# A change to a kernel

A Trainium2 kernel in raw Bass. Each change is traced through the code before it is run; then its result is given, and at the end why.

## The inputs

From the reference program:

~~~python
D_MODEL = 1024
BATCH = 1
SEQ = 512
DEPTH = 1
CTX_LEN = 256
GRID_W = 64
D_MIX = D_MODEL
D_ATTN = D_MIX // 2
D_CONV = D_MIX - D_ATTN
HEAD_DIM = 64
N_Q_HEADS = D_ATTN // HEAD_DIM
N_KV_HEADS = 2
GROUP = N_Q_HEADS // N_KV_HEADS
ROPE_AXIS_DIM = HEAD_DIM // 2
ROPE_THETA = 10000.0
Q_BLOCK = 128
CONV_WIDTH = 31
CONV_PAD = (CONV_WIDTH - 1) // 2
EPS = 1e-6
Q_LO, Q_HI = 0, D_ATTN
K_LO, K_HI = Q_HI, Q_HI + N_KV_HEADS * HEAD_DIM
V_LO, V_HI = K_HI, K_HI + N_KV_HEADS * HEAD_DIM
ZA_LO, ZA_HI = V_HI, V_HI + D_ATTN
GLU_LO, GLU_HI = ZA_HI, ZA_HI + 2 * D_CONV
ZC_LO, ZC_HI = GLU_HI, GLU_HI + D_CONV
D_IN = ZC_HI
N_MIXERS = 2
MIX_WIDTH = 3 * D_MODEL // 4
MEM_WIDTH = D_MODEL - MIX_WIDTH
MEM_HEADS = 4
MEM_HEAD_DIM = MEM_WIDTH // MEM_HEADS
MEM_TOKENS = 256
RWKV_HEADS = MIX_WIDTH // HEAD_DIM
DECAY_LORA = 64
ICLR_LORA = 64
GATE_LORA = 128
RWKV_COLS = 3 * MIX_WIDTH + DECAY_LORA + ICLR_LORA + GATE_LORA
RWKV_IN = RWKV_COLS + MEM_WIDTH
D_FF = 4 * D_MODEL
def setup_inputs(seed=0):
    out = dict(first_inputs(seed))
    for name, value in second_inputs(seed + 1).items():
        if name != "x":
            out[name + "_2"] = value
    return out
def setup_inputs(seed=0):
    import zlib
    import numpy as np
    out = dict(_drawn_inputs(seed))
    spreads = {}
    factors = {'ctx': 3.117,
     'b_mod': 2.964,
     'q_norm_w': 8.0,
     'k_norm_w': 8.0,
     'conv_b': 7.034,
     'conv_ln_w': 3.613,
     'conv_ln_b': 8.0,
     'b_pw': 5.864,
     'mem_norm_g_2': 8.0,
     'mem_q_norm_g_2': 8.0,
     'mem_k_norm_g_2': 8.0,
     'rw_w2_2': 4.837,
     'rw_a0_2': 3.578,
     'rw_k_k_2': 11.239,
     'rw_lnx_g_2': 11.696,
     'rw_lnx_b_2': 55.264,
     'norm_ffn_g_2': 3.637,
     'rw_r_k_2': 3.107}
    for name, (base, spread) in spreads.items():
        noise = np.random.default_rng([zlib.crc32(name.encode()), seed]).standard_normal(out[name].shape)
        drawn = base * np.exp(spread * noise) if base else spread * noise
        out[name] = jnp.asarray(drawn.astype(out[name].dtype))
    for name, factor in factors.items():
        out[name] = (out[name] * factor).astype(out[name].dtype)
    return out
~~~

## The kernel

This version passes the check below. Parts that the changes do not touch are left out, as marked.

~~~python
from contextlib import ExitStack
import numpy as np
import concourse.bass as bass
from concourse import mybir
F32 = mybir.dt.float32
F32R = mybir.dt.float32r
ALU = mybir.AluOpType
ACT = mybir.ActivationFunctionType
AX = mybir.AxisListType.X
P = 128
D = 1024
DK = D // P
# ... lines 13 to 23 left out
NP = 6
C = 64
NC = S // C
G = 4
PARITIES = 2
HEADS = 2
LEVELS = (2, 4, 8, 16, 32)
# ... lines 31 to 46 left out
MU_CHAIN = 2 * len(LEVELS)
ROTATE_7 = -1
TURN_LAG, VALUE_LAG = 2, 3
PROBS, TURNED = 2 * VALUE_LAG, 4
# ... lines 51 to 69 left out
TAB = [("cos", S), ("sin", S), ("reset", S), ("rot", P), ("heads", P), ("ones", P), ("ident", P),
       ("eye", C), ("before", C), ("upto", C), ("m1", C), ("m1t", C)] + [(f"m{b}", C) for b in LEVELS]
# ... lines 72 to 77 left out
BLOCKS = (["kmem0", "kmem1"]
# ... lines 79 to 88 left out
BLOCK_AT = {n: i for i, n in enumerate(BLOCKS)}
# ... lines 90 to 92 left out
SPLIT_AT = {n: i for i, n in enumerate(SPLIT)}
# ... lines 94 to 97 left out
BEFORE = [max((a for a in range(b) if SLOT[a] == SLOT[b]), default=None) for b in range(len(BLOCKS))]
OUT_ORDER = (4, 5, 6, 7, 0, 1, 2, 3)
CAT_ORDER = (0, 1, 2, 3, 4, 6, 7, 5)
BESIDE_CHAIN = [[("k", 2, 4)], [("k", 4, 6)], [("k", 6, DK)], [("r", 0, 2)], [("r", 2, 5)], [("r", 5, DK)]]
CHAIN = range(1, NC - 1)
assert len(BESIDE_CHAIN) == len(CHAIN) and MU_CHAIN + len(CHAIN) + 4 == MUNITS + MAHEAD + 1
def beside_chain(p, x):
    return f"{x}_{p + 2}" if p + 2 < NP else {"k": "qm0", "r": "qm1"}[x]
def beside_level(p, b):
    last = {LEVELS[0]: ["gm"], LEVELS[1]: ["gv"], LEVELS[3]: ["gg"]}.get(b, []) if p else []
    following = {LEVELS[1]: ["v"], LEVELS[3]: ["bon"]}.get(b, []) if p + 1 < NP else []
    return [f"{x}_{p - 1}" for x in last] + [f"{x}_{p + 1}" for x in following]
QZ_BLOCKS = [f"q{j}" for j in range(NQ)] + [f"zc{i}" for i in range(CK)] + [f"za{j}" for j in range(NQ)]
def psum_order():
    o = [(n, 1, None) for n in ("mem_sum", "ctx_sum", "kmem0", "kmem1", "hs0", "hs1")]
    rotation = [None]
    def add(*names):
        o.extend((n, 1, rotation[0]) for n in names)
    add("shift_lo", "shift_hi", "x_sum", "scale_lo", "scale_hi", "shift_t", "scale_t", "vmem")
    for i in range(CK):
        add(f"a{i}", f"g{i}")
    add("kx", "kc", "hs2", "rot0", "hs3", "vx", "v_lo")
    for n, x in enumerate(QZ_BLOCKS):
        add(x)
        if n == 0:
            add("v_hi")
        elif n <= NQ:
            add(f"hs{3 + n}", f"rot{n}")
    add("gate_lo", "gate_hi")
    for u in range(STEPS + VALUE_LAG):
        if u < STEPS:
            for h in range(2):
                o.append((f"s{u}_{h}", 2, 2 * h))
        t, v = u - TURN_LAG, u - VALUE_LAG
        for h in range(2):
            if 0 <= t < STEPS:
                for x in range(2):
                    o.append((f"pt{t}_{h}_{x}", 1, 4 + x))
            if h == 0 and v >= 0 and v % QT == 0:
                o.append((f"o{v // QT}", 1, 6))
        if u in BESIDE_ATTENTION:
            o.append((BESIDE_ATTENTION[u], 1, 7))
    add(*(f"out{m}" for m in range(DK)), "h1_sum", "wdad", "gd")
    side = [0]
    def aside(*names):
        for n in names:
            o.append((n, 1, side_banks[0][side[0] % len(side_banks[0])]))
            side[0] += 1
    side_banks = [(4, 5)]
    def memory_unit(i):
        if i < MUNITS:
            aside(f"e{i}")
        if 0 <= i - MAHEAD < MUNITS:
            aside(f"et{i - MAHEAD}")
        v = i - MAHEAD - 1
        if v >= 0 and v % 8 == 0:
            o.append((f"mo{v // 8}", 1, 7))
    add(*(f"{x}_0" for x in "kwArv"), "kks_0", "bon_0", *(f"{x}_1" for x in "wAkr"), "kks_1")
    for p in range(NP):
# ... lines 157 to 164 stand in the diff
            aside(*beside_level(p, b))
            if final:
                memory_unit(2 * n)
            if b == LEVELS[2]:
                aside(f"mv_{p}")
            if b != LEVELS[-1]:
                o.extend((f"x{b}_{p}_{h}", 2, (first + 2 * h + 2) % 4) for h in range(HEADS))
            else:
                o.extend((f"xf_{p}_{h}", 1, 2 + h) for h in range(HEADS))
            if final:
                memory_unit(2 * n + 1)
        o.extend((f"wu_{p}_{h}", 1, h) for h in range(HEADS))
        if p + 2 < NP:
            aside(f"w_{p + 2}", f"A_{p + 2}")
        if not final:
            aside(beside_chain(p, "k"))
        o.append((f"gr_{p}", 2, 2))
        o.append((f"f_{p}", 2, 0))
        o.append((f"yu_{p}", 2, 4 if final else 6))
        if final:
            side_banks[0] = (6, 3)
        for n in CHAIN:
            o.append((f"h_{p}_{n}", 1, n % 2))
            if n == CHAIN[0]:
                o.append((f"yh_{p}", 1, 2))
            if n == G and p == NP - 2:
                aside("hs8")
            aside(*(beside_chain(p, x) for x, lo, hi in BESIDE_CHAIN[n - 1] if lo == 0 and not final))
            if final:
                memory_unit(MU_CHAIN + n - 1)
        if p + 2 < NP:
            aside(f"kks_{p + 2}")
        elif not final:
            aside("hs9")
    for n, x in enumerate(("gm", "gv", "gg")):
        memory_unit(MU_CHAIN + len(CHAIN) + n)
        o.append((f"{x}_{NP - 1}", 1, n % 2))
    memory_unit(MU_CHAIN + len(CHAIN) + 3)
    rotation[0] = None
    add(*(f"mix{m}" for m in range(DK)), "h2_sum")
    for h in range(HALVES):
        add(*(f"up{m}" for m in range(h * FH_TILES, (h + 1) * FH_TILES)), *(f"down{h}_{m}" for m in range(DK)))
    return o
def tiles(name):
    kind = name.split("_")[0]
    if kind in ("nf", "na", "ka", "gr", "f", "yu") or kind.startswith("x") and kind[1:].isdigit():
        return 4
    if kind in ("xf", "mv", "wu", "h", "yh") and name.count("_") >= 1 or kind.startswith("y") and kind[1:].isdigit():
        return 2
    return 2 if kind.startswith("o") and kind[1:].isdigit() else 1
def psum_plan():
    last, fulls, frees, at, plan = [None] * 8, [0] * 8, [0] * 8, 0, {}
    for name, n, pinned in psum_order():
        here = at % 8 if pinned is None else at % 8 % 7 if pinned == ROTATE_7 else pinned
        fulls[here] += tiles(name)
        frees[here] += 1
        before = []
        for b in range(here, here + n):
            if last[b] is not None and last[b] not in before:
                before.append(last[b])
            last[b] = name
        assert name not in plan, name
        plan[name] = (here, n, fulls[here], frees[here], before)
# ... lines 228 to 235 left out
def build(nc, small, tables, xT, ctxT, memT, weights, saved, outT):
    plan = psum_plan()
    with ExitStack() as ctx:
# ... lines 239 to 300 left out
        B = [region(at + i * S, NC, C) for i in range(2)]; at += 2 * S
        KD = [region(at + i * S, NC, C) for i in range(2)]; at += 2 * S
        AR = [region(at, 2, NC, C)]; at += 2 * S
        AV, KKN = region(at, S), region(at + S, S); at += 2 * S
        AR.append(region(at, 2, NC, C)); at += 2 * S
# ... lines 306 to 308 left out
        H = region(at, NC, C); at += S
        BV = [BV0, TB[:, TAT["cos"][0]:TAT["cos"][0] + S]]
        half = at
        TM, TAM, WU = (region(half + i * 2 * S, G, HEADS, 2 * C) for i in range(3))
# ... lines 313 to 315 left out
        NT, Y, TK, TV, MAK, MRK = (region(at + i * S, NC, C) for i in range(6)); at += 6 * S
        GT, RP, FB = (region(at + i * S, NC, C) for i in range(3)); at += 3 * S
        def heads_first(x):
            return x.rearrange("p (h c) t -> p h c t", h=HEADS)
        def pairs_first(x):
            return x.rearrange("p (c h) t -> p c h t", h=HEADS)
        XT, XN = (heads_first(XX[:, i, :].rearrange("p (n t) -> p n t", t=C)) for i in range(2))
        NT, Y, MAK, MRK = map(heads_first, (NT, Y, MAK, MRK))
        TK, TV = map(pairs_first, (TK, TV))
# ... lines 325 to 354 left out
        def mask(name, *times):
            m = tab(name)
            for _ in times:
                m = m[:, None]
            return m.to_broadcast([P, *times, C])
        def rows(half):
            return slice(half * DH, (half + 1) * DH)
        def by_head(name):
            return bank(name).rearrange("p (h c k t) -> p h c k t", h=HEADS, c=G, k=2)
        def flipped(name):
            return bank(name).rearrange("p (h k c t) -> p h k c t", h=HEADS, k=2, c=G)
# ... lines 366 to 415 left out
        def is_full(name):
            return full[plan[name][0]], plan[name][2]
# ... lines 418 to 432 left out
        def free_inc(ins, name):
            ins.then_inc(free[plan[name][0]], 1)
# ... lines 435 to 441 left out
        for n, (name, frees, _) in enumerate(sigmoids):
# ... lines 443 to 447 left out
        head_at = {name: n for n, (name, _) in enumerate(heads)}
        block = ctx.enter_context(nc.Block())
        @block.sync
        def _(sp):
# ... lines 452 to 456 left out
            for b, name in enumerate(BLOCKS):
# ... lines 458 to 469 left out
                if BEFORE[b] is not None:
                    before = last_product(BLOCKS[BEFORE[b]])
                    if before in SPLIT_AT and BLOCKS[BEFORE[b]] not in ("k", "v"):
                        sp.wait_ge(w_low, SPLIT_AT[before] + 1)
                    elif before is None:
                        mod_seen += 1
                        sp.wait_ge(mod_block_used, mod_seen)
                    else:
                        sp.wait_ge(*is_full(before))
# ... lines 479 to 496 left out
        def _(pe):
            order = iter(psum_order())
            def take(name, w=None, rows=slice(0, P)):
                assert next(order)[0] == name, name
                for before in plan[name][4]:
                    pe.wait_ge(*is_free(before))
# ... lines 503 to 522 left out
            def split_product(block_name, out, high, low, order=range(DK), first=True, last=True, each=None):
# ... lines 524 to 526 left out
                for n, k in enumerate(order):
# ... lines 528 to 607 left out
            for n, x in enumerate(QZ_BLOCKS):
# ... lines 609 to 615 left out
                elif n <= NQ:
# ... lines 617 to 729 left out
            def low_rank(p):
                pe.wait_ge(low_used, 1)
                for h, x in enumerate("wA"):
# ... lines 733 to 753 left out
            QH = [(q, h) for q in range(PARITIES) for h in range(HEADS)]
            def flipped_products(p):
                a, b = AR[p % 2][:, 0], B[p % 2]
                take(f"nf_{p}")
                out = flipped(f"nf_{p}")
                for k, (x, y) in enumerate(((b, a), (a, b))):
                    for c in range(G):
                        for q, h in QH:
                            ins = pe.matmul(out[rows(1 - q), h, k, c, :], x[rows(h), 2 * c + q, :],
                                            y[rows(h), 2 * c + q, :], start=True, stop=True)
                            if (k, c) == (1, G - 1):
                                full_inc(ins, f"nf_{p}")
            def key_products(name, p, x):
                take(name)
                out = by_head(name)
# ... lines 769 to 774 left out
            def times_inverse(name, h):
                out = take(name, G * C).rearrange("p (c t) -> p c t", c=G)
# ... lines 777 to 782 left out
            def inverse_update(name, h):
                take(name)
                out = bank(name).rearrange("p (k c t) -> p k c t", k=2, t=C)
# ... lines 786 to 796 left out
            def last_update(name, h):
                out = take(name, G * C).rearrange("p (c t) -> p c t", c=G)
# ... lines 799 to 804 left out
            def masked_values(p):
                pe.wait_ge(*is_free(f"ka_{p}"))
                pe.wait_ge(*is_free(f"tv_{p}"))
                out = take(f"mv_{p}").rearrange("p (h c t) -> p h c t", h=HEADS, c=G)
                for c in range(G):
                    for h in range(HEADS):
                        for q in range(PARITIES):
                            ins = pe.matmul(out[rows(q), h, c, :], MAK[rows(q), h, c, :], TV[rows(q), c, h, :],
                                            start=True, stop=True)
                            if (c, h) == (G - 1, HEADS - 1):
# ... lines 815 to 823 left out
            def transitions(p):
                take(f"gr_{p}")
                out = by_parity(f"gr_{p}").rearrange("p q (c n) -> p q c n", c=G)
                for c in range(G):
                    for q, h in QH:
                        ins = pe.matmul(out[rows(h), q, c, :], WU[rows(q), c, h, 0:C], TM[rows(q), c, h, :],
# ... lines 830 to 832 left out
            def two_terms(name, first, second):
                take(name)
                out = by_parity(name)
                for c in range(G):
                    for n, (x, y) in enumerate((first, second)):
                        for q, h in QH:
                            ins = pe.matmul(out[rows(h), q, c * C:(c + 1) * C], x(q, c, h), y(q, c, h),
# ... lines 840 to 844 left out
            def from_state(p, n):
                for h in range(HEADS):
                    ins = pe.matmul(yh[rows(h), n * C:(n + 1) * C], state(n)[rows(h)], RP[rows(h), n, :],
# ... lines 848 to 850 left out
            def next_state(p, n):
                out = take(f"h_{p}_{n}", C)
                for h in range(HEADS):
# ... lines 854 to 865 left out
            for p in range(NP):
# ... lines 867 to 869 left out
                key_products(f"na_{p}", p, B[p % 2])
                pe.wait_ge(kd_ready, p + 1)
                key_products(f"ka_{p}", p, KD[p % 2])
                v3 = V0.rearrange("p (c t) -> p c t", c=NC)
                for x, src in (("ta", AR[p % 2][:, 0]), ("tb", B[p % 2]), ("tk", KD[p % 2]), ("tv", v3)):
                    if x == "tv":
# ... lines 876 to 878 left out
                for b in LEVELS:
                    for h in range(HEADS):
# ... lines 881 to 885 left out
                    if p and b == LEVELS[0]:
                        gn_mean(p - 1)
                    if p and b == LEVELS[1]:
                        gn_square(p - 1)
                    if p and b == LEVELS[3]:
                        gate_low_rank(p - 1)
                    if p + 1 < NP and b == LEVELS[1]:
                        project_part(f"v_{p + 1}", 0, DK // 2)
                    if p + 1 < NP and b == LEVELS[3]:
                        bonus_sum(p + 1)
                    if p == NP - 1:
                        memory_unit(2 * LEVELS.index(b))
                    if b == LEVELS[2]:
                        masked_values(p)
                    for h in range(HEADS):
                        pe.wait_ge(*is_free(f"y{b}_{p}_{h}"))
                        if b != LEVELS[-1]:
# ... lines 903 to 905 left out
                        if p + 1 < NP and b == LEVELS[1] and h == 0:
                            project_part(f"v_{p + 1}", DK // 2, DK)
                    if p == NP - 1:
                        memory_unit(2 * LEVELS.index(b) + 1)
                    prev = b
                for h in range(HEADS):
# ... lines 912 to 919 left out
                for h in range(HEADS):
                    pe.wait_ge(*is_free(f"wu_{p}_{h}"))
                pe.wait_ge(*is_free(f"tb_{p}"))
                pe.wait_ge(*is_free(f"na_{p}"))
# ... lines 924 to 926 left out
                two_terms(f"f_{p}", (lambda q, c, h: TM[rows(q), c, h, 0:C], lambda q, c, h: WU[rows(q), c, h, C:2 * C]),
                          (lambda q, c, h: TK[rows(q), c, h, :], lambda q, c, h: TV[rows(q), c, h, :]))
                two_terms(f"yu_{p}", (lambda q, c, h: WU[rows(q), c, h, C:2 * C], lambda q, c, h: TM[rows(q), c, h, C:2 * C]),
                          (lambda q, c, h: TV[rows(q), c, h, :], lambda q, c, h: MRK[rows(q), h, c, :]))
# ... lines 931 to 954 left out
                elif p + 1 < NP:
                    head_sums(9)
            for n, step in enumerate((gn_mean, gn_square, gate_low_rank)):
# ... lines 958 to 985 left out
        def _(act):
# ... lines 987 to 991 left out
            def rms(name, out, w, scale, eps, done):
                act.wait_ge(*is_full(name))
                free_inc(act.activation(out, bank(name, w), ACT.Ln, bias=eps, scale=scale), name)
# ... lines 995 to 1013 left out
            def head_squares(name, w=S, weight=None, rot_before=None):
# ... lines 1015 to 1017 left out
                if weight is not None:
                    if rot_before is not None:
                        act.wait_ge(*is_free(rot_before))
                    free_inc(act.activation(QW[:, 0:w], bank(name, w), ACT.Copy, scale=weight), name)
# ... lines 1022 to 1026 left out
            def copy_out(name, out, w=None, src=None):
                act.wait_ge(*is_full(name))
                free_inc(act.activation(out, bank(name, w) if src is None else src, ACT.Copy), name)
# ... lines 1030 to 1047 left out
            def modulation_rows(g, rows):
                for i, h in enumerate(("lo", "hi")):
                    act.wait_ge(*is_full(f"{g}_{h}"))
                    free_inc(act.activation(rows[0:2, i * S:(i + 1) * S], bank(f"{g}_{h}", S, slice(0, 2)),
# ... lines 1052 to 1055 left out
            def weights_high(q):
# ... lines 1057 to 1059 left out
                elif group(q) == 0:
                    act.wait_ge(*is_full("x_sum"))
                elif group(q) == 1:
                    act.wait_ge(*is_full("cvar"))
                elif group(q) == 2:
# ... lines 1065 to 1076 left out
            for n, x in enumerate(IN_BLOCKS):
# ... lines 1078 to 1098 left out
            def exp_scores(i, out, name, w):
                free_inc(act.activation(out, bank(name, w), ACT.Exp,
# ... lines 1101 to 1104 left out
            for u in range(STEPS + TURN_LAG):
                for h in range(2):
                    i = 2 * u + h
                    if u < STEPS:
                        act.wait_ge(negmax, i + 1)
                        if i >= PROBS:
                            before = i - PROBS
                            act.wait_ge(*is_full(f"pt{before // 2}_{before % 2}_1"))
# ... lines 1113 to 1129 left out
                    for n in (u - 11, u - 10):
                        sigmoid_end(f"conv{n}")
            weights_high(SPLIT_AT["out0"])
            weights_high(SPLIT_AT["out0"] + 1)
            for k in OUT_ORDER:
                act.wait_ge(*is_free(f"o{k}" if k < NQ else f"pw{k - NQ}"))
                act.activation(OUTH[:, k, :], CAT[:, k, :], ACT.Copy).then_inc(out_high, 1)
            for m in range(DK):
                if m + 2 < DK:
                    weights_high(SPLIT_AT["out0"] + m + 2)
                act.wait_ge(*is_free(f"out{m}"))
                act.activation(SQ1[:, m, :], X[:, m, :], ACT.Square).then_inc(res_squares, 1)
            weights_high(SPLIT_AT["wdad"])
            weights_high(SPLIT_AT["gd"])
            rms("h1_sum", RS[:, 0, :], S, 1.0 / D, EPS, rstd)
            act.wait_ge(x_saved, 16 * DK)
            for k in range(DK):
                act.wait_ge(normed, 3 + DK + k)
                act.activation(UHX[:, k, :], U[:, k, :], ACT.Copy).then_inc(u_high, 1)
            def shift_start(name, n, out):
                act.wait_ge(*is_full(name))
                act.activation(out, bank(name), ACT.Copy, scale=MU1[:, n:n + 1]).then_inc(partial, 1)
                if group(SPLIT_AT[name] + 2) == 2:
                    weights_high(SPLIT_AT[name] + 2)
            act.wait_ge(consts_ready, 1)
            shift_start("wdad", MU_WDAD, T1)
            shift_start("gd", MU_GD, T2)
            act.wait_ge(*is_free("wdad"))
            sigmoid("wd", T1[0:DH, :], scale=-2.0, rows=slice(0, DH))
            act.wait_ge(*is_free("gd"))
            sigmoid("gd_sig", T2, out=SGD)
            def memory_unit(i):
                if i < MUNITS:
                    act.wait_ge(negmax, 2 * STEPS + i + 1)
                    if i > MAHEAD:
                        act.wait_ge(*is_full(f"et{i - MAHEAD - 1}"))
                    exp_scores(i, MPR[:, i % (MAHEAD + 1), :], f"e{i}", SM)
                if 0 <= i - MAHEAD < MUNITS:
                    copy_out(f"et{i - MAHEAD}", MPT[:, (i - MAHEAD) % 2, :], SM)
            def values_out(p):
                copy_out(f"yu_{p}", CAT[:, p, :].rearrange("p (c q t) -> p q c t", c=G, q=PARITIES),
                         src=by_parity(f"yu_{p}")[:, :, 0:G * C].rearrange("p q (c t) -> p q c t", c=G))
            def pair_inputs(p):
                if p:
                    act.wait_ge(ab_ready, p)
                    act.wait_ge(r_ready, p)
                for i, (x, out) in enumerate((("w", EL), ("A", AV))):
                    act.wait_ge(*is_full(f"{x}_{p}"))
                    sigmoid(f"{x}_{p}", bank(f"{x}_{p}"), out=out, bias=NEG[:, i * NP + p:i * NP + p + 1])
                if p >= 2:
                    values_out(p - 2)
                shift_start(f"k_{p}", MU_PAIR + 3 * p, K0)
                act.wait_ge(scan_done, p + 1)
                act.activation(T1, T1, ACT.Exp, scale=-DECAY)
                link(act.activation(EL, LG, ACT.Exp, scale=-DECAY))
                act.activation(LG, LG, ACT.Exp, scale=DECAY).then_inc(exps_done, 1)
                act.wait_ge(*is_free(f"k_{p}"))
                if p:
# ... lines 1188 to 1193 stand in the diff
                               bias=float(0.5 * np.log(KK_SCALE))).then_inc(kk_rs, 1)
            def pair_values(p):
                if p:
                    act.wait_ge(*is_full(f"tv_{p - 1}"))
                    act.wait_ge(*is_free(f"bon_{p - 1}"))
                shift_start(f"v_{p}", MU_PAIR + 3 * p + 2, V0)
            def gn_squares(p):
                act.wait_ge(*is_free(f"gm_{p}"))
                act.activation(HS[:, 1, :], CAT[:, p, :], ACT.Square).then_inc(gn_sq, 1)
# ... lines 1203 to 1215 stand in the diff
                                 src=bank(f"mv_{p}").rearrange("p (h c t) -> p c h t", c=G, h=HEADS))
                    if p and b == LEVELS[0]:
                        gn_squares(p - 1)
                    if p and b == LEVELS[1]:
                        gn_rstd(p - 1)
                    if p == NP - 1:
                        memory_unit(2 * LEVELS.index(b))
                        memory_unit(2 * LEVELS.index(b) + 1)
                    if p + 1 < NP and b == LEVELS[1]:
                        pair_values(p + 1)
                for h in range(HEADS):
                    copy_out(f"wu_{p}_{h}", WU[:, :, h, :], src=bank(f"wu_{p}_{h}").rearrange("p (c n) -> p c n", c=G))
                if p + 2 < NP:
                    pair_inputs(p + 2)
                else:
                    values_out(p)
                if p == NP - 2:
                    head_norm("qm0")
                    head_norm("qm1")
            def mixed_high(k):
                act.activation(CATH[:, k, :], CAT[:, k, :], ACT.Copy).then_inc(cat_high, 1)
            act.wait_ge(*is_free(f"gr_{NP - 2}"))
            for n in range(len(CHAIN)):
                memory_unit(MU_CHAIN + n)
                if n < NP - 1:
                    act.wait_ge(*is_free(f"gg_{n}"))
                    mixed_high(n)
            weights_high(SPLIT_AT["mix0"])
            memory_unit(MU_CHAIN + len(CHAIN))
            gn_squares(NP - 1)
            memory_unit(MU_CHAIN + len(CHAIN) + 1)
            gn_rstd(NP - 1)
            memory_unit(MU_CHAIN + len(CHAIN) + 2)
            for j in range(2):
                act.wait_ge(*is_free(f"mo{j}"))
                mixed_high(NP + j)
            act.wait_ge(*is_free(f"gg_{NP - 1}"))
            mixed_high(CAT_ORDER[-1])
            for q in range(SPLIT_AT["mix0"], len(SPLIT)):
                name = SPLIT[q - 1]
                if name.startswith("mix"):
                    m = int(name[3:])
                    act.wait_ge(*is_free(name))
                    act.activation(SQ2[:, m, :], X[:, m, :], ACT.Square).then_inc(res_squares, 1)
                    if m == DK - 1:
                        rms("h2_sum", RS[:, 1, :], S, 1.0 / D, EPS, rstd)
                        for k in range(DK):
                            act.wait_ge(normed, 3 + 2 * DK + k)
                            act.activation(UH[:, k, :], U[:, k, :], ACT.Copy).then_inc(u_high, 1)
                if name.startswith("up"):
                    m = int(name[2:])
                    t = m % FH_TILES
                    act.wait_ge(*is_full(name))
                    free_inc(act.activation(FS[:, t, :], bank(name), ACT.Relu), name)
                    act.wait_ge(*is_free(name))
                    act.activation(FS[:, t, :], FS[:, t, :], ACT.Square).then_inc(h_relu, 1)
                    act.wait_ge(h_relu, m + 1)
                    act.activation(FH[:, t, :], FS[:, t, :], ACT.Copy).then_inc(h_high, 1)
# ... lines 1274 to 1276 left out
        def _(vec):
# ... lines 1278 to 1295 left out
            def add_squares(tiles, m, ready):
# ... lines 1297 to 1299 left out
                ins = vec.tensor_tensor(tiles[:, 0, :], tiles[:, 0, :], tiles[:, m, :], ALU.add)
# ... lines 1301 to 1321 left out
            for i in range(2):
                vec.wait_ge(head_rs, i + 1)
                free_inc(scaled_product(KMEM[:, i, :], bank(f"kmem{i}", SM), col("mkn"), HR[:, i, 0:SM]), f"kmem{i}")
# ... lines 1325 to 1327 left out
            for k in range(DK):
                ins = vec.tensor_tensor(U[:, k, :], X[:, k, :], RS[:, 0, :], ALU.mult)
            link(ins)
            def modulation_columns(g, i, bias):
                vec.wait_ge(*is_full(f"{g}_t"))
                b = cols(bias, 0, DK)[:, :, None].to_broadcast([P, DK, 2])
                free_inc(vec.tensor_tensor(MOD[:, i], bank(f"{g}_t", 2 * DK).rearrange("p (k w) -> p k w", k=DK),
# ... lines 1335 to 1363 left out
            def glu(i):
# ... lines 1365 to 1367 left out
                free_inc(vec.tensor_tensor(GLU[:, i, PAD:PAD + S], bank(f"a{i}"), s, ALU.mult), f"a{i}")
            def convolve(i, lo, hi):
                vec.wait_ge(*is_free(f"a{i}"))
                sums = (CV[:, i, :], CT)
                for t in range(lo, hi):
# ... lines 1373 to 1380 left out
                    elif t == 1:
# ... lines 1382 to 1389 left out
            def rotary(n, rs):
                link(vec.tensor_tensor(T1, QW[:], tab("cos"), ALU.mult))
                vec.wait_ge(*is_full(f"rot{n}"))
                free_inc(vec.tensor_tensor(T2, bank(f"rot{n}"), tab("sin"), ALU.mult), f"rot{n}")
# ... lines 1394 to 1402 left out
            for n, x in enumerate(IN_BLOCKS):
# ... lines 1404 to 1407 left out
                if x == "k":
# ... lines 1409 to 1413 left out
                    free_inc(scaled_product(KTT[:, 0:SC], bank("kc", SC), col("kn"), HR[:, 1, 0:SC]), "kc")
                if n > SPLIT_AT["q0"] and n <= SPLIT_AT["q0"] + NQ:
                    queries(int(IN_BLOCKS[n - 1][1]))
                if x[0] == "z":
# ... lines 1418 to 1420 left out
                    free_inc(vec.tensor_tensor(out[:, int(x[2]), :], bank(x), s, ALU.mult), x)
# ... lines 1422 to 1448 left out
            def gated_heads(j):
                vec.wait_ge(*is_full(f"o{j}"))
                free_inc(vec.tensor_tensor(CAT[:, j, :], bank(f"o{j}"), ZA[:, j, :], ALU.mult), f"o{j}")
            vec.wait_ge(*is_free("za3"))
            for u in range(STEPS + VALUE_LAG):
                if u >= QT + VALUE_LAG and (u - VALUE_LAG) % QT == 0:
                    gated_heads((u - VALUE_LAG) // QT - 1)
                if 15 <= u < 15 + CK:
                    n = u - 15
                    vec.wait_ge(*is_full(f"pw{n}"))
                    free_inc(scaled_product(CAT[:, NQ + n, :], bank(f"pw{n}"), col("b_pw", n), ZC[:, n, :], ALU.add),
                             f"pw{n}")
                if u == 7:
# ... lines 1462 to 1464 left out
                    free_inc(ins, "cmean")
# ... lines 1466 to 1489 left out
            for n, k in enumerate(OUT_ORDER):
# ... lines 1491 to 1495 left out
            for m in range(DK):
# ... lines 1497 to 1499 left out
                free_inc(scaled_sum(X[:, m, :], bank(f"out{m}"), MOD[:, 2, m, 0:1], X[:, m, :]), f"out{m}")
# ... lines 1501 to 1516 left out
            free_inc(shift_end("wdad", 1, MU_WDAD, T1), "wdad")
# ... lines 1518 to 1520 left out
            free_inc(shift_end("gd", 2, MU_GD, T2), "gd")
# ... lines 1522 to 1526 left out
            def memory_queries(i):
                vec.wait_ge(head_rs, 9 + i)
                free_inc(scaled_product(QM[:, i, :], bank(f"qm{i}"), col("mqn"), HR[:, i, :]), f"qm{i}")
            def memory_heads(j):
                vec.wait_ge(*is_full(f"mo{j}"))
                free_inc(vec.tensor_copy(CAT[:, NP + j, :], bank(f"mo{j}")), f"mo{j}")
# ... lines 1533 to 1539 left out
            def pair_input(p, x):
                i = "krv".index(x)
                free_inc(shift_end(f"{x}_{p}", 3 + 3 * p + i, MU_PAIR + 3 * p + i, (K0, R0, V0)[i]), f"{x}_{p}")
            def weights_after(p, x):
                if group(SPLIT_AT[f"{x}_{p}"] + 2) == 2:
                    weights_low(SPLIT_AT[f"{x}_{p}"] + 2)
# ... lines 1546 to 1553 left out
            def changed_key(p):
                vec.wait_ge(sig_out, sig_at[f"A_{p}"][0] + 1)
                link(vec.tensor_scalar(QW[:], AV, col("k_a", p), KA1[:, p:p + 1], ALU.mult, ALU.add))
                vec.wait_ge(*is_free(f"k_{p}"))
                link(vec.tensor_tensor(QW[:], QW[:], K0, ALU.mult))
                vec.wait_ge(*is_free(f"r_{p}"))
                scaled_product(T2, R0, col("r_k", p), QW[:]).then_inc(bonus_in, 1)
            def least_norm(p):
                vec.wait_ge(*is_full(f"kks_{p}"))
                free_inc(vec.tensor_scalar(HR[:, 0, :], bank(f"kks_{p}"), KK_LEAST, None, ALU.max), f"kks_{p}")
            def bonus(p):
# ... lines 1565 to 1568 left out
                free_inc(vec.tensor_tensor(BV[p % 2], bank(f"bon_{p}"), V0, ALU.mult), f"bon_{p}")
            def decayed_r(p):
                vec.wait_ge(exps_done, p + 1)
                vec.tensor_copy(ELC[p % 2], EL[:, C - 1:S:C])
                if p >= 2:
                    vec.wait_ge(*is_full(f"ka_{p - 2}"))
                vec.tensor_tensor(AR[p % 2][:, 1], chunks(R0), chunks(EL), ALU.mult).then_inc(r_ready, 1)
            def unit_key(p):
                vec.wait_ge(kk_rs, p + 1)
                scaled_product(KKN, K0, col("k_k", p), HR[:, 0, :]).then_inc(key_step, 1)
            def decayed_a(p):
                vec.wait_ge(key_step, 3 * p + 1)
                if p >= 2:
                    vec.wait_ge(*is_full(f"ta_{p - 2}"))
                vec.scalar_tensor_tensor(out=AR[p % 2][:, 0], in0=chunks(KKN), scalar=-1.0, in1=chunks(T1),
                                         op0=ALU.mult, op1=ALU.mult).then_inc(key_step, 1)
            def decayed_b(p):
                vec.wait_ge(key_step, 3 * p + 2)
                vec.tensor_tensor(KKN, KKN, AV, ALU.mult).then_inc(key_step, 1)
                vec.wait_ge(key_step, 3 * p + 3)
                if p >= 2:
                    vec.wait_ge(*is_full(f"tb_{p - 2}"))
                vec.tensor_tensor(B[p % 2], chunks(KKN), chunks(LG), ALU.mult).then_inc(ab_ready, 1)
            def gn_centre(p):
                vec.wait_ge(*is_full(f"gm_{p}"))
                free_inc(scaled_sum(CAT[:, p, :], bank(f"gm_{p}"), -1.0 / DH, CAT[:, p, :]), f"gm_{p}")
            def gn_finish(p):
                o = CAT[:, p, :]
                vec.wait_ge(gn_rs, p + 1)
                link(scaled_product(o, o, col("lnx_g", p), HR[:, 1, :]))
                scaled_sum(o, o, col("lnx_b", p), BV[p % 2], ALU.add).then_inc(gn_done, 1)
            def gate(p):
                o = CAT[:, p, :]
                vec.wait_ge(gn_done, p + 1)
                vec.wait_ge(*is_full(f"gg_{p}"))
                free_inc(vec.tensor_tensor(o, bank(f"gg_{p}"), o, ALU.mult), f"gg_{p}")
            def mixed_low(n):
                k = CAT_ORDER[n]
                vec.wait_ge(cat_high, n + 1)
                vec.tensor_tensor(CATL[:, k, :], CAT[:, k, :], CATH[:, k, :].bitcast(F32), ALU.subtract
                                  ).then_inc(cat_low, 1)
            for p in range(2):
                denominator(f"w_{p}")
                denominator(f"A_{p}")
                running_sums(p)
                for x in "kr":
                    pair_input(p, x)
                    weights_after(p, x)
                changed_key(p)
                least_norm(p)
                if p == 0:
                    pair_input(0, "v")
                    weights_after(0, "v")
                    bonus(0)
                    decayed_r(0)
                    unit_key(0)
                    decayed_a(0)
                    decayed_b(0)
                else:
                    decayed_r(1)
            for p in range(NP):
                vec.wait_ge(*is_full(f"nf_{p}"))
                vec.tensor_tensor(NT, flipped(f"nf_{p}")[:, :, 0], mask("before", HEADS, G), ALU.mult)
                free_inc(vec.tensor_tensor(XN, flipped(f"nf_{p}")[:, :, 1], mask("m1", HEADS, G), ALU.mult), f"nf_{p}")
                vec.wait_ge(*is_full(f"na_{p}"))
                link(vec.tensor_tensor(XT, by_head(f"na_{p}")[:, :, :, 0], mask("m1t", HEADS, G), ALU.mult))
                x3 = XX.rearrange("p k (n t) -> p (k n) t", t=C)
                vec.tensor_tensor(x3, x3, mask("eye", 2 * NC), ALU.add).then_inc(x_first, 1)
# ... lines 1637 to 1646 stand in the diff
                        vec.wait_ge(*is_full(name))
                        free_inc(vec.tensor_tensor(Y[:, h], bank(name, G * C).rearrange("p (c t) -> p c t", c=G),
# ... lines 1649 to 1658 stand in the diff
                        decayed_b(p + 1)
                    for h in range(HEADS):
                        if b != LEVELS[-1]:
                            name = f"x{b}_{p}_{h}"
                            vec.wait_ge(*is_full(name))
                            new, old = (y[:, at:at + 2 * (S - b)].rearrange("p (k n) -> p k n", k=2)[:, :, 0:G * C]
                                        .rearrange("p k (n two b) -> p k n two b", two=2, b=b)[:, :, :, 0, :]
                                        for y, at in ((bank_on(name), b), (work, XX_AT + h * G * C + b)))
                        else:
                            name = f"xf_{p}_{h}"
                            vec.wait_ge(*is_full(name))
                            new, old = (y.rearrange("p (n two b) -> p n two b", two=2, b=b)[:, :, 1, :]
                                        for y in (bank(name, G * C), XX[:, 0, h * G * C:(h + 1) * G * C]))
                        free_inc(vec.tensor_tensor(old, new, old, ALU.add), name)
                    if p and b == LEVELS[2]:
                        gn_finish(p - 1)
                    if p and b == LEVELS[3]:
                        gate(p - 1)
# ... lines 1677 to 1690 stand in the diff
                vec.wait_ge(*is_full(f"f_{p}"))
                elc = ELC[p % 2].rearrange("p (c q) -> p q c", q=PARITIES)[:, :, :, None].to_broadcast([P, PARITIES, G, C])
                free_inc(vec.tensor_tensor(by_pair(FB), by_parity(f"f_{p}")[:, :, 0:G * C].rearrange(
                    "p q (c t) -> p q c t", c=G), elc, ALU.mult), f"f_{p}")
                free_inc(vec.tensor_tensor(by_pair(RP), gr[:, :, :, C:2 * C], by_pair(AR[p % 2][:, 1]),
                                           ALU.add), f"gr_{p}")
                for n in CHAIN:
                    name = f"h_{p}_{n}"
                    vec.wait_ge(*is_full(name))
                    free_inc(scaled_sum(H[:, n + 1, :], bank(name, C), ELC[p % 2][:, n:n + 1], FB[:, n, :]), name)
                    if p == NP - 1:
                        memory_unit(MU_CHAIN + n - 1)
                    if p == NP - 2 and n == G:
                        memory_queries(0)
                    if p + 2 < NP:
                        if n == 1:
                            denominator(f"w_{p + 2}")
                        if n == 2:
                            denominator(f"A_{p + 2}")
                        if n == 3:
                            running_sums(p + 2)
                        if n == 4:
                            pair_input(p + 2, "k")
                        if n == 5:
                            weights_after(p + 2, "k")
                if p + 2 < NP:
                    pair_input(p + 2, "r")
                vec.wait_ge(*is_free(f"yu_{p}"))
# ... lines 1719 to 1729 stand in the diff
            gn_centre(NP - 1)
            for n in range(3):
                mixed_low(n)
            weights_low(SPLIT_AT["mix0"])
            gn_finish(NP - 1)
            gate(NP - 1)
            memory_heads(1)
            for n in range(3, DK - 1):
                mixed_low(n)
            mixed_low(DK - 1)
            vec.wait_ge(x_in, 32)
            for q in range(SPLIT_AT["mix0"], len(SPLIT) + 1):
                name = SPLIT[q - 1]
                if name.startswith("mix"):
                    m = int(name[3:])
                    vec.wait_ge(*is_full(name))
                    free_inc(vec.tensor_tensor(X[:, m, :], bank(name), X[:, m, :], ALU.add), name)
                    if m > 1:
                        add_squares(SQ2, m - 1, (res_squares, DK + m))
                    if m == DK - 1:
                        add_squares(SQ2, m, (res_squares, DK + m + 1))
                        normalise(5, 1, "g_ffn", lambda k: normed_low(2, k))
                if name.startswith("up"):
                    m = int(name[2:])
                    t = m % FH_TILES
                    vec.wait_ge(h_high, m + 1)
                    vec.tensor_tensor(FL[:, t, :], FS[:, t, :], FH[:, t, :].bitcast(F32), ALU.subtract
                                      ).then_inc(h_low, 1)
                if name.endswith(f"_{DOWN_BLOCKS - 1}"):
                    product = name.rsplit("_", 1)[0]
                    m = int(product.split("_")[1])
                    vec.wait_ge(*is_full(product))
                    free_inc(vec.tensor_tensor(X[:, m, :], bank(product), X[:, m, :], ALU.add), product)
                if q + 1 < len(SPLIT):
                    weights_low(q + 1)
def tables_of_shapes():
    t = {}
    tok = np.arange(S)
    dim = np.arange(P) % DH
    half = DH // 2
    freq = (10000.0 ** (-(np.arange(0, half, 2, dtype=np.float32)) / np.float32(half))).astype(np.float32)
    pos = np.where((dim < half)[:, None], (tok // GRID_W)[None, :], (tok % GRID_W)[None, :]).astype(np.float32)
    ang = pos * freq[dim % (half // 2)][:, None]
    t["cos"], t["sin"] = np.cos(ang), np.sin(ang)
    t["reset"] = np.broadcast_to((tok % C != 0).astype(np.float32), (P, S))
    rot = np.zeros((P, P), np.float32)
    for d in range(P):
        if d % half < half // 2:
            rot[d + half // 2, d] = -1.0
            rot[d, d + half // 2] = 1.0
    t["rot"] = rot
    r, c = np.arange(P)[:, None], np.arange(P)[None, :]
    t["heads"] = r // DH == c // DH
    t["ones"] = np.ones((P, P))
    t["ident"] = r == c
    r, c = np.arange(P)[:, None] % C, np.arange(C)[None, :]
    t["eye"] = r == c
    t["before"] = r < c
    t["upto"] = r <= c
# ... lines 1789 to 1791 left out
    for b in LEVELS:
# ... lines 1793 to 1799 left out
def kernel(**inputs):
# ... lines 1801 to 1814 left out
    def block(name):
# ... lines 1816 to 1820 left out
        for i, g in enumerate(("shift", "scale", "gate")):
# ... lines 1822 to 1874 left out
    vec = {
        "norm_w": columns(a["norm_w"][0]), "b_shift": columns(b_mod[0:D]), "b_scale": columns(b_mod[D:2 * D]),
        "b_gate": columns(b_mod[2 * D:]), "qn": columns(two([a["q_norm_w"][0]] * 2)),
        "kn": columns(two([a["k_norm_w"][0]] * 2)), "conv_b": columns(a["conv_b"][0]),
        "ln_w": columns(a["conv_ln_w"][0]), "ln_b": columns(a["conv_ln_b"][0]), "b_pw": columns(a["b_pw"][0]),
        "conv_w": conv_w.T.reshape(CK, P, TAPS).transpose(1, 0, 2).reshape(P, -1),
# ... lines 1881 to 1901 left out
~~~

## The check

Each version is built for the chip and then run in the instruction-level simulator with its race detector on. The run must end, and the outputs must be finite and agree with the reference within bounds. A version can fail by a data race, a semaphore race, a deadlock, NaN or inf, wrong values, a read of memory that it has not written, or a refusal by the build. The simulator fills memory that was never written with NaN and refuses most reads of bytes that still belong to an earlier tile.

## Change 1, to the kernel above

~~~diff
--- before.py
+++ after.py
@@ -157,8 +157,8 @@
         final = p == NP - 1
         if final:
             side_banks[0] = (4, 5, 6)
-        o.extend([(f"nf_{p}", 2, 0), (f"na_{p}", 2, 2), (f"ka_{p}", 2, 4)])
-        o.extend((f"{x}_{p}", 1, n) for n, x in enumerate(("ta", "tb", "tk", "tv")))
+        o.extend([(f"nf_{p}", 2, 0), (f"na_{p}", 2, 2), (f"ka_{p}", 2, 6)])
+        o.extend((f"{x}_{p}", 1, n) for n, x in zip((0, 1, 4, 5), ("ta", "tb", "tk", "tv")))
         for n, b in enumerate(LEVELS):
             first = n % 2 * 2
             o.extend((f"y{b}_{p}_{h}", 1, first + h) for h in range(HEADS))
@@ -1188,6 +1188,7 @@
                     act.wait_ge(*is_full(f"kks_{p - 1}"))
                 act.activation(HS[:, 0, :], K0, ACT.Square, scale=col("k_k", p)).then_inc(kk_sq, 1)
                 shift_start(f"r_{p}", MU_PAIR + 3 * p + 1, R0)
+            def key_norm(p):
                 act.wait_ge(*is_free(f"kks_{p}"))
                 link(act.activation(HR[:, 0, :], HR[:, 0, :], ACT.Ln, scale=KK_SCALE))
                 act.activation(HR[:, 0, :], HR[:, 0, :], ACT.Exp, scale=-0.5,
@@ -1203,13 +1204,17 @@
             def gn_rstd(p):
                 rms(f"gv_{p}", HR[:, 1, :], S, 1.0 / DH, GN_EPS, gn_rs)
             pair_inputs(0)
+            key_norm(0)
             pair_values(0)
             pair_inputs(1)
+            key_norm(1)
             for p in range(NP):
                 if p:
                     act.wait_ge(*is_full(f"yu_{p - 1}"))
                 for x, out in (("ta", TAM[:, :, :, 0:C]), ("tb", TM[:, :, :, 0:C]), ("tk", TK), ("tv", TV)):
                     copy_out(f"{x}_{p}", out, src=bank(f"{x}_{p}").rearrange("p (c h t) -> p c h t", c=G, h=HEADS))
+                if p and p + 1 < NP:
+                    key_norm(p + 1)
                 for b in LEVELS:
                     if b == LEVELS[3]:
                         copy_out(f"mv_{p}", TAM[:, :, :, C:2 * C],
@@ -1637,10 +1642,7 @@
                 free_inc(vec.tensor_tensor(TM[:, :, :, C:2 * C].rearrange("p c h t -> p h c t"),
                                            by_head(f"na_{p}")[:, :, :, 1], mask("upto", HEADS, G), ALU.mult),
                          f"na_{p}")
-                vec.wait_ge(*is_full(f"ka_{p}"))
-                vec.tensor_tensor(MAK, by_head(f"ka_{p}")[:, :, :, 0], mask("before", HEADS, G), ALU.mult)
-                free_inc(vec.tensor_tensor(MRK, by_head(f"ka_{p}")[:, :, :, 1], mask("upto", HEADS, G), ALU.mult),
-                         f"ka_{p}")
+                late = p + 1 if p and p + 1 < NP else None
                 for b in LEVELS:
                     for h in range(HEADS):
                         name = f"y{b}_{p}_{h}"
@@ -1649,10 +1651,19 @@
                                                    mask(f"m{b}", G), ALU.mult), name)
                     if p and b == LEVELS[0]:
                         gn_centre(p - 1)
+                    if b == LEVELS[0 if p == NP - 1 else 1]:
+                        vec.wait_ge(*is_full(f"ka_{p}"))
+                        vec.tensor_tensor(MAK, by_head(f"ka_{p}")[:, :, :, 0], mask("before", HEADS, G), ALU.mult)
+                        free_inc(vec.tensor_tensor(MRK, by_head(f"ka_{p}")[:, :, :, 1], mask("upto", HEADS, G),
+                                                   ALU.mult), f"ka_{p}")
                     if p == NP - 1:
                         memory_unit(2 * LEVELS.index(b))
                     if p + 1 < NP and b == LEVELS[1]:
                         decayed_a(p + 1)
+                        if late:
+                            changed_key(late)
+                            decayed_r(late)
+                            weights_after(late, "r")
                     if p + 1 < NP and b == LEVELS[2]:
                         pair_input(p + 1, "v")
                     if p + 1 < NP and b == LEVELS[3]:
@@ -1677,14 +1688,14 @@
                     if p == NP - 1:
                         memory_unit(2 * LEVELS.index(b) + 1)
                     if p + 1 < NP:
-                        if b == LEVELS[2]:
-                            weights_after(p + 1, "v")
                         if b == LEVELS[0]:
                             unit_key(p + 1)
                         if b == LEVELS[3]:
                             bonus(p + 1)
                 def by_pair(x):
                     return x.rearrange("p (c q) t -> p q c t", q=PARITIES)
+                if p + 1 < NP:
+                    weights_after(p + 1, "v")
                 vec.wait_ge(*is_full(f"gr_{p}"))
                 gr = by_parity(f"gr_{p}").rearrange("p q (c n) -> p q c n", c=G)
                 vec.tensor_tensor(by_pair(GT), gr[:, :, :, 0:C], mask("eye", PARITIES, G), ALU.add).then_inc(gt_ready, 1)
@@ -1719,11 +1730,7 @@
                 vec.wait_ge(*is_full(f"yh_{p}"))
                 free_inc(vec.tensor_tensor(CAT[:, p, :], bank(f"yh_{p}"), CAT[:, p, :], ALU.add), f"yh_{p}")
                 if p + 2 < NP:
-                    weights_after(p + 2, "r")
-                if p + 2 < NP:
-                    changed_key(p + 2)
                     least_norm(p + 2)
-                    decayed_r(p + 2)
                 elif p + 1 < NP:
                     memory_queries(1)
             memory_unit(MU_CHAIN + len(CHAIN))
~~~

### Trace

1. The hunks in order.
 - PSUM plan: `ka_p` moves from banks 4-5 to 6-7. `tk`, `tv` move from banks 2, 3 to 4, 5; `ta`, `tb` stay on 0, 1.
 - ScalarE: the tail of `pair_inputs` (wait on `kks_p` free, Ln and Exp on `HR[:, 0, :]`, `kk_rs`) becomes `key_norm(p)`. It is called after `pair_inputs(0)` and `pair_inputs(1)`, and for p+1 after the four copies of pair p, p = 1..4.
 - VectorE: the `ka_p` reads into MAK, MRK move into the level loop, at level 4 (level 2 in the last pair), after the Y products.
 - VectorE: `changed_key`, `decayed_r`, `weights_after(.., "r")` for pair p+1 move from the end of pair p-1 to level 4 of pair p, p = 1..4.
 - VectorE: `weights_after(p+1, "v")` moves from level 8 to after the levels.
 - VectorE: at the end of the pair only `least_norm(p+2)` stays.

2. Plan banks. `take` waits for the former owner of each bank. TensorE's visible order is nf, na, ka, then the transposes, and the plan gives the same order, so `assert next(order)[0] == name` holds. `ka_p` on 6-7 must wait for earlier owners there: `yu_{p-1}` is `(…, 2, 4 if final else 6)`, so `yu_{p-1}` for p-1 < 5 holds 6-7. ScalarE frees that by `values_out(p-1)`. For p = 0, 6-7 come from the rotation of `add`, whose owners are among k, w, A, r, v, kks, bon.

3. Question: is `values_out(p-1)` ahead of what needs `ka_p`? For p-1 <= 3, `values_out(p-1)` runs inside `pair_inputs(p+1)`, at the end of ScalarE's trip p-1 (`pair_inputs(p + 2)` with that trip's p). It stands after sigmoids on `w_{p+1}`, `A_{p+1}`. Then the same call does `shift_start(k_{p+1})`, `scan_done`, `kk_sq`, `shift_start(r_{p+1})`. None of these is behind `ka_p` on TensorE if k and r run beside the chain of p-1. For p-1 = 4, `values_out(4)` is direct. This closes.

4. The transposes. `tk`, `tv` on 4, 5. Side banks before the last pair are (4, 5), and the last pair uses (4, 5, 6) from its start. Owners left on 4, 5 at trip p are side tiles such as `k_{p+1}`, `r_{p+1}`, `kks_{p+1}` (aside at the end of trip p-1). The new edge is that `tk_p`, `tv_p` must wait for the last side tiles on 4 and 5.

5. Count the side tiles. In trip p-1 < 4 the order near the end is `w_{p+1}`, `A_{p+1}`, `k_{p+1}`, the chain's `r_{p+1}`, `kks_{p+1}`. The last two are `r` and `kks`, on 4 and 5 in some order; w, A, k lie under them. So `tk_p`/`tv_p` wait for `r_{p+1}` and `kks_{p+1}` free. `r` is freed by VectorE's `pair_input(p+1, "r")`, after the chain of trip p-1. `kks` is freed by `least_norm(p+1)`, at the end of that trip. Both precede trip p on VectorE, and neither needs `tk_p`. In the old plan `ka` held 4-5 and had the same wait.

6. Does `kks_{p+1}` itself get made? TensorE needs ScalarE's `kk_sq`, in `pair_inputs(p+1)`, which stays ahead of `key_norm`. There the line `act.wait_ge(*is_full(f"kks_{p - 1}"))` is kept. `kks_{p+1}`'s product does not need `key_norm`. `least_norm(p+1)` waits for `kks` full and writes `HR[:, 0, :]`. Former readers of `HR[:, 0]` are `unit_key(p)` on VectorE, at level 2 of trip p-1, behind which `least_norm(p+1)` stands in queue on the same engine. `unit_key` is followed by `decayed_a` waiting `key_step >= 3p+1`, so it has completed. ScalarE's `key_norm(p)` precedes it through `kk_rs`.

7. `key_norm(p+1)` on ScalarE in trip p is after the copies of `ta..tv`. It needs `kks_{p+1}` free: done at the end of VectorE's trip p-1. Its result `kk_rs` (value p+2) is wanted by `unit_key(p+1)` at the close of level 2 in trip p. ScalarE's copies need TensorE's transposes, which need `tb`, `tk` inputs: `AR`, `B[p%2]`, `KD[p%2]`, none from pair p+1. No cycle. For p = 0 `key_norm(1)` comes before the loop, and needs `least_norm(1)`, in VectorE's preamble. Range: calls cover 0, 1, 2..5; `kk_rs` is raised in order.

8. HR sharing: `gn_rstd` writes `HR[:, 1, :]`; other rows, so disjoint from row 0. The `head_norm("qm0")` calls in ScalarE trip 4 come after `key_norm(5)` in trip 4; `unit_key(5)` reads row 0 at level 2 of VectorE's trip 4. Which rows head_norm writes is partly unprinted, `HR[:, i, :]` from `memory_queries`; its order against that read is as before, since `qm` sums follow later chain work.

9. `changed_key(late)` moved. It uses QW, reads AV, K0, R0, writes T2, raises `bonus_in`. `late` = p+1 = 2..5; the removed calls were p+2 = 2..5: same set, values in the same order. Waits: `A` sigmoid out, `k`, `r` free, all by trip p-1. Who else touches T2, AV, QW, K0, R0 between? `decayed_b(p+1)` reads AV, `KKN *= AV`, at level 16 and after; `unit_key(p+1)` reads K0, earlier. Next `pair_inputs(p+2)` writes EL, AV, K0 at the end of ScalarE's trip p, behind `ab_ready >= p+2` and `r_ready >= p+2`. With its own argument q = p+2 the wait is `ab_ready, q`, `r_ready, q`: that demands decayed_r of pairs 0..q-1, including p+1. This closes AV, EL, and R0's read by `decayed_r`. `changed_key(p+1)` stands ahead of `decayed_r(p+1)` on VectorE; its last op raises `bonus_in` only, but `bonus_sum` on TensorE, then `bonus` in VectorE's trip p before `decayed_b`'s successors, follow it.

10. `bonus_in` consumers. TensorE's `bonus_sum(p + 1)` is at level 16 in trip p; its T2 is now written at level 4 of that trip. TensorE's order before that: at level 8 `masked_values`, before which `is_free(ka_p)`: VectorE gives it at level 4 before `changed_key`. No cycle. T2 is overwritten by whom else? From `h1_sum` on, ScalarE writes T2 only in `shift_start("gd")`. VectorE's unseen `running_sums`, `denominator` bodies are for later pairs at the chain, after `bonus(p+1)` waited for `bon`.

11. `decayed_r(late)` writes `AR[q%2][:, 1]` and `ELC[q%2]`, q = p+1. It waits for `ka_{p-1}` full, a product before, long done. ELC of parity (p+1)%2 was read in trip p-1's chain, ahead in VectorE's queue. Does anything read them before trip p+1? `key_products(ka_{p+1})`, `na_{p+1}`, `kd_ready` in the key path; the producer of KD is unprinted ScalarE/GpSimd work. RP in trip p-1 reads `AR[(p-1)%2][:, 1]` and frees `gr_{p-1}`; TensorE waits for that before `yh_{p-1}`, and VectorE waits for `yh_{p-1}` full at the end of that trip: safe. The wait `exps_done >= q+1` is raised in `pair_inputs(q)` in trip p-1. EL, LG remain until `pair_inputs(p+2)`, gated.

12. MAK, MRK late. MAK readers: `masked_values(p)` at level 8, waits `ka_p` free. MRK reader: `yu_p`, later on TensorE after that wait. WAR: MAK in trip p overwrites what `masked_values(p-1)` read; that product's completion is observed through `wu`/`gr` of trip p-1, and `yu_{p-1}` reads MRK, completed by `vec.wait_ge(*is_free(f"yu_{p}"))` at trip end. Closed.

13. `ka_p` holds 6-7 until level 4. Who else wants 6-7 in that span? For non-final p, side banks are (4, 5), and `yu_p` comes later. In the final trip side banks are (4, 5, 6) and `mo` takes 7. Side tiles there: `gm_4`, `e0`, `e1`.. At level 2: `aside(gm_4)`, `memory_unit(0)`: e0, `memory_unit(1)`: e1. Third of these lands on bank 6 somewhere, waiting for `ka_5` free. `side[0] % 3` decides; `gm_4` itself may be on 6. VectorE at level 2: Y products for both heads, `gn_centre(4)` which waits `gm_4` full, and only then the `ka_5` reads.

14. So evaluate `side[0]`. It starts at 0. Preamble uses `add`, no aside. Trip 0 (p=0): levels: level 4 `v_1`, level 16 `bon_1`, level 8 `mv_0`: 3. Then `w_2`,`A_2`: 5; `beside_chain(0,"k")`: 6; chain: entries with lo == 0: `("k",2,4)` no, `("r",0,2)` yes: 7; `kks_2`: 8. Trips 1..3: gm, gv, gg, v, bon, mv = 6, plus w, A, k, r, kks = 5, so 11 each: 8+33 = 41. Trip 4: 6 levels = 47; no w, A; `qm0` 48; chain: `hs8` at n == 4, `qm1` at n = 4: 50; `hs9`: 51. Final trip starts at 51; 51 % 3 = 0, so `gm_4` is on bank 4, e0 on 5, e1 (memory_unit(1)) on 6.

15. Test e1 on bank 6: TensorE `memory_unit(1)` after the level-2 updates `x2_5`, waits `ka_5` free. VectorE: Y products, `gn_centre(4)` (gm_4 on bank 4, issued before), then `ka_5` reads at `LEVELS[0]` because p is final, then `memory_unit(0)`. TensorE's `ka_5` was issued long before. So the free comes. The final-trip special case places it exactly so. `memory_unit(0)` on TensorE uses bank 5, after `tv_5` freed by ScalarE. Closes.

16. `gm_4` on bank 4 follows `tk_5`, freed by ScalarE's copies, ahead of its level loop. In non-final trips `gm_{p-1}` at side 8 % 2 = 0, bank 4 for p = 1, same closure. Level 4: `gv_{p-1}`, `v_{p+1}`: `gv` is freed by ScalarE `gn_rstd`, `v` by `pair_input(p+1,"v")` at level 8. ScalarE `gn_rstd` precedes `pair_values`. Fine.

17. Banks 2-3: `y4` uses `first` = 2 and `x2` uses 2-3 next; before, `tk`/`tv` held them, now `na_p` does. `na_p` is freed by VectorE before levels. `ta`, `tb` on 0, 1 follow `nf_p`, freed earlier. x2 on banks (0+2) % 4 = 2, reads follow. Closes. `masked_values` waits for `tv_p` free explicitly. TensorE's later reads of TK: `tk_p` free must be seen; TensorE waits `tb_p`, `na_p` free, and `tv_p` free on ScalarE's in-order copies implies `tk_p`: ScalarE finishes `tk` before `tv`. The plan also: `mv`/side tiles take bank 4 after tk.

18. `weights_after` order. Weights low conversions: SPLIT order is unprinted; the order on VectorE becomes, in trip p: `r_{p+1}` at level 4, then `v_{p+1}` after levels, `k_{p+2}` at n = 5. Formerly: r_{p+1} at end of p-1, v_{p+1} at level 8, k_{p+2}. Same relative order, so `w_low` counts keep meaning. `weights_after(r_{p+1})` splits entry index+2, maybe the k of p+2 (order k, r, v gives k_{p+2}); `v` gives r_{p+2}, used in the chain. `k_{p+2}` is first projected at chain n=1, after VectorE's level 4 of trip p. If order is instead such that r+2 is `v_{p+1}`, it is needed at level 4 on TensorE: `project_part(v_{p+1}, 0, ...)` at level 4, before the `y4` wait but VectorE's level-4 Y needs only the y products already issued, so still no cycle. r+2 group 2 needs ScalarE's high half, from `shift_start(r)` in trip p-1. Likewise `v`+2 needs `shift_start(v)` at ScalarE level 4. If v+2 were needed before `gr_p`, the first projection would be k in the chain, later than `gr_p`. Closes.

19. Weighing: every moved wait meets a producer that does not stand behind it, with the final trip's bank 6 the sharpest: e1 behind `ka_5`, closed by `LEVELS[0 if p == NP - 1 else 1]`. The remaining risk is T2, QW and the SPLIT order in unprinted lines. The forecast is that the version passes.

Verdict before the run: it passes the check (chance of passing: 77 in 100).

### Result

The version passed the check. It also gave the right result on a Trainium2 chip.

## Why change 1 passed

A near version deadlocked:

~~~text
DeadlockException: Deadlock detected!
simulate(): machine quiescent with 27 timeline(s) still parked — deadlock:
  core 0 I-10984: parked on SemWait { wait: SyncWait { sync_type: semaphore, id: 100, ant_name: Some("psum_full0"), wait_mode: sem_ge_imm, wait_value: Some(33), wait_reg: None }, receive_overhead_ns: 7 }
  core 0 I-244: parked on SemWait { wait: SyncWait { sync_type: semaphore, id: 173, ant_name: Some("weights_low_ready"), wait_mode: sem_ge_imm, wait_value: Some(40), wait_reg: None }, receive_overhead_ns: 0 }
[cut]
~~~

From that version to this one (the hunks that bear on the fault; one other is left out):

~~~diff
--- before.py
+++ after.py
@@ -159,5 +159,5 @@
             side_banks[0] = (4, 5, 6)
         o.extend([(f"nf_{p}", 2, 0), (f"na_{p}", 2, 2), (f"ka_{p}", 2, 6)])
-        o.extend((f"{x}_{p}", 1, n) for n, x in enumerate(("ta", "tb", "tk", "tv")))
+        o.extend((f"{x}_{p}", 1, n) for n, x in zip((0, 1, 4, 5), ("ta", "tb", "tk", "tv")))
         for n, b in enumerate(LEVELS):
             first = n % 2 * 2
@@ -1640,8 +1640,8 @@
                 x3 = XX.rearrange("p k (n t) -> p (k n) t", t=C)
                 vec.tensor_tensor(x3, x3, mask("eye", 2 * NC), ALU.add).then_inc(x_first, 1)
+                free_inc(vec.tensor_tensor(TM[:, :, :, C:2 * C].rearrange("p c h t -> p h c t"),
+                                           by_head(f"na_{p}")[:, :, :, 1], mask("upto", HEADS, G), ALU.mult),
+                         f"na_{p}")
                 late = p + 1 if p and p + 1 < NP else None
-                if late:
-                    least_norm(late)
-                    pair_input(late, "r")
                 for b in LEVELS:
                     for h in range(HEADS):
@@ -1652,9 +1652,5 @@
                     if p and b == LEVELS[0]:
                         gn_centre(p - 1)
-                    if b == LEVELS[0]:
-                        free_inc(vec.tensor_tensor(TM[:, :, :, C:2 * C].rearrange("p c h t -> p h c t"),
-                                                   by_head(f"na_{p}")[:, :, :, 1], mask("upto", HEADS, G), ALU.mult),
-                                 f"na_{p}")
-                    if b == LEVELS[1]:
+                    if b == LEVELS[0 if p == NP - 1 else 1]:
                         vec.wait_ge(*is_full(f"ka_{p}"))
                         vec.tensor_tensor(MAK, by_head(f"ka_{p}")[:, :, :, 0], mask("before", HEADS, G), ALU.mult)
~~~

PSUM slots decide it. TensorE takes banks in `psum_order` sequence, and `take` waits until the former owner is freed (rule from the code).

In the near version `tk_p` sits on bank 2, which `na_p` holds, and VectorE frees `na_p` only inside `LEVELS[0]`, after waiting for `y2_p_h`. TensorE issues `y2_p_h` after `tk_p`. So `tk_0` waits for VectorE and VectorE waits for `y2_0_0`, already in pair 0. `y2_0_0` is on bank 0, which fits the message's wait on `psum_full0`. The message names no tile, but counting `tiles` on bank 0 along `psum_order` gives 33 at `y2_0_0`, if each unpinned tile moves the rotation on by one bank (those lines are left out); the `weights_low_ready` wait is likely a consequence.

The passing version cuts the cycle twice: `zip((0, 1, 4, 5), …)` takes `tk`, `tv` off banks 2 and 3, and the `TM` product that frees `na_p` stands before `for b in LEVELS`. The kernel before the change had `tk` on 2 and was protected by the early free alone.

A second trap is the last pair. Side index 51 puts `gm_4` on bank 4, `e0` on 5 and `e1` on 6, behind `ka_5`. TensorE takes `e1` at level 2, before the level-4 products, so reading `ka_5` at level 4 would also close a cycle (not run). `LEVELS[0 if p == NP - 1 else 1]` prevents it.

The trace in hindsight. The forecast was right. Steps 14 and 15 decided the last-pair risk, and 51 recounts correctly. The other cycle was closed by steps 4 and 5, which find `tk_p` on banks 4, 5 behind side tiles, and by step 17's remark that `na_p` is freed before the levels.

Step 17 is false in "`x2` uses 2-3 next": `x2` precedes `y4`, with head 0 on banks 2-3 and head 1 on 0-1.

Step 18 is false in "first projected at chain n=1" (that entry is `("k", 2, 4)`, a second part) and in "later than `gr_p`": `aside(beside_chain(p, "k"))` places `k_{p+2}` before `gr_p`. It still closes, as `weights_after(p + 1, "v")` precedes VectorE's wait for `gr_p`.

Step 2's owners for p = 0, step 10's claim on T2, step 8's `head_norm` and step 18's SPLIT order rest on left-out lines. The pass shows only that no failure came of them in these runs.

To carry over. When PSUM tiles change banks or a read that frees one moves later, check for each new owner that the freeing instruction does not wait on a product that TensorE issues after that owner's `take`, including in the last trip, where the side banks differ.
